# A change to a kernel

A Trainium2 kernel in raw Bass. Each change is traced through the code before it is run; then its result is given, and at the end why.

## The inputs

From the reference program:

~~~python
D_MODEL = 1024
BATCH = 1
SEQ = 512
DEPTH = 1
DEC_BATCH = 8
DEC_SEQ = 8
PAST_LEN = 2048
PAGE_SIZE = 128
R_HEAD_DIM = 64
R_HEADS = D_MODEL // (2 * R_HEAD_DIM)
R_WIDTH = R_HEADS * R_HEAD_DIM
DECAY_LORA = 64
AAA_LORA = 64
GATE_LORA = 128
LNX_EPS = 64e-5
F_HEAD_DIM = 64
F_HEADS = D_MODEL // (2 * F_HEAD_DIM)
F_WIDTH = F_HEADS * F_HEAD_DIM
Q_BLOCK = 128
N_EXPERTS = 64
TOP_K = 6
N_GROUPS = 8
TOPK_GROUPS = 4
EXPERT_FF = 256
SHARED_FF = 256
ROUTED_SCALE = 2.5
NORM_EPS = 1e-6
OFF_R = 0
OFF_K = OFF_R + R_WIDTH
OFF_V = OFF_K + R_WIDTH
OFF_WLO = OFF_V + R_WIDTH
OFF_ALO = OFF_WLO + DECAY_LORA
OFF_GLO = OFF_ALO + AAA_LORA
R_COLS = OFF_GLO + GATE_LORA
OFF_FQ = R_COLS
OFF_FK = OFF_FQ + F_WIDTH
OFF_FV = OFF_FK + F_WIDTH
OFF_FF = OFF_FV + F_WIDTH
OFF_GR = OFF_FF + F_HEADS
OFF_GF = OFF_GR + D_MODEL
IN_COLS = OFF_GF + D_MODEL
kernel_name = 'rwkv7_fox_moe_adaln_step'
F32 = jnp.float32
~~~

The reference program's inputs, by name, type and shape:

~~~text
x_prompt: float32 [1, 512, 1024]
x_sample: float32 [8, 8, 1024]
c_prompt: float32 [1, 1024]
c_sample: float32 [8, 1024]
cache_k: float32 [160, 128, 8, 64]
cache_v: float32 [160, 128, 8, 64]
cache_logf: float32 [160, 128, 8]
page_table: int32 [8, 16]
state_wkv: float32 [8, 8, 64, 64]
state_shift: float32 [8, 1024]
w_ada: float32 [1024, 6144]
b_ada: float32 [6144]
norm1_g: float32 [1024]
w_in: float32 [1024, 5384]
mu_shift: float32 [1792]
w0: float32 [512]
w_w2: float32 [64, 512]
a0: float32 [512]
w_a2: float32 [64, 512]
w_g2: float32 [128, 512]
k_k: float32 [512]
k_a: float32 [512]
r_k: float32 [8, 64]
lnx_w: float32 [512]
lnx_b: float32 [512]
b_f: float32 [8]
w_br_r: float32 [512, 1024]
w_br_f: float32 [512, 1024]
w_out: float32 [1024, 1024]
norm2_g: float32 [1024]
w_router: float32 [1024, 64]
e_bias: float32 [64]
w_exp_gate: float32 [64, 1024, 256]
w_exp_up: float32 [64, 1024, 256]
w_exp_down: float32 [64, 256, 1024]
w_sh_gate: float32 [1024, 256]
w_sh_up: float32 [1024, 256]
w_sh_down: float32 [256, 1024]
normf_g: float32 [1024]
~~~

## The kernel

This version passes the check below. Parts that the changes do not touch are left out, as marked.

~~~python
from contextlib import ExitStack
import numpy as np
import concourse.bass as bass
from concourse import mybir
ALU = mybir.AluOpType
ACT = mybir.ActivationFunctionType
AX = mybir.AxisListType
F32 = mybir.dt.float32
I32 = mybir.dt.int32
U32 = mybir.dt.uint32
D = 1024
DC = D // 128
NP_ = 512
NB = 8
NS = 8
NSM = NB * NS
NT = NP_ + NSM
NTP = NP_ // 128
NTT = NTP + 1
# ... lines 20 to 24 left out
RCH = RC // 128
# ... lines 26 to 31 left out
NE = 64
TOPK = 6
# ... lines 34 to 36 left out
LNX_EPS = 64e-5
DECAY_MAX = float(np.exp(-0.5))
# ... lines 39 to 44 stand in the diff
       'e_bias', 'w_exp_gate', 'w_exp_up', 'w_exp_down', 'w_sh_gate', 'w_sh_up', 'w_sh_down', 'normf_g']
OUTS = [('y_prompt', (1, NP_, D)), ('y_sample', (NB, NS, D)), ('k_prompt', (1, NP_, H, HD)),
# ... lines 47 to 51 left out
def build(nc, t, o):
    ctx = ExitStack()
    with ctx:
        ARENA = 53156
        arena = ctx.enter_context(nc.sbuf_tensor("arena", [128, ARENA], F32))
        psum = ctx.enter_context(nc.psum_tensor("psum", [128, 8, 512], F32))
        def view(off, *dims):
            n = int(np.prod(dims))
            assert off + n <= ARENA, (off, dims)
            a = arena[:, off:off + n]
            if len(dims) == 2:
                a = a.rearrange("p (a b) -> p a b", a=dims[0])
            elif len(dims) == 3:
                a = a.rearrange("p (a b c) -> p a b c", a=dims[0], b=dims[1])
            return a
# ... lines 67 to 71 left out
        def sem(name):
            return ctx.enter_context(nc.semaphore(name))
        def scratch(name, shape, dt=F32):
            return nc.dram_tensor(name, shape, dt).ap()
        ident, ones = take(128), take(128)
        up_incl, up_strict, low_neg, blk64 = take(128), take(128), take(128), take(128)
# ... lines 78 to 99 left out
        CONST = at[0]
# ... lines 101 to 104 left out
        hT = take(DC, NCOL)
        PM = take(RCH, NT)
# ... lines 107 to 112 stand in the diff
        table = view(end0, 132).bitcast(I32)[0:1]
        x_all = view(small0, NTT, D)
        bcast = view(small0 + NTT * D, 2, 2, D)
# ... lines 116 to 119 left out
        QKV0 = PM0 + RCH * NT
# ... lines 121 to 172 left out
        h2 = view(small0 + 2 * 2304, NTT, D)
# ... lines 174 to 180 left out
        def route(*dims):
            a = view(rt[0], *dims)
            rt[0] += int(np.prod(dims))
            assert rt[0] <= PM0 + RCH * NT
            return a
        score, biased, masked = route(NTT, NE), route(NTT, NE), route(NTT, NE)
        top8, gtop, gscore, gmask, gpen = route(NTT, 8, 8), route(NTT, 8), route(NTT, 8), route(NTT, 8), route(NTT, 8)
        gidx_u, gidx = route(NTT * 8).bitcast(U32).rearrange("p (a b) -> p a b", a=NTT), route(NTT, 8)
        geq = route(NTT, 8, 4)
        etop, eidx_u, eidx = route(NTT, 8), route(NTT * 8).bitcast(U32).rearrange("p (a b) -> p a b", a=NTT), route(NTT, 8)
# ... lines 191 to 214 stand in the diff
        wgu = [view(ring0 + 6144 * k, 2, DC, EFF) for k in range(2)]
        wdn = [view(ring0 + 6144 * k + 4096, 2, D) for k in range(2)]
        ye = [view(PM0 + 1024 * k, D) for k in range(2)]
        sile, acte, acteT = [[view(PM0 + 2048 + 256 * (2 * j + k), 256) for k in range(2)] for j in range(3)]
        acteT = [a.rearrange("p (c s) -> p c s", c=2) for a in acteT]
        ykb = [view(ring0 + 6144 * k, TOPK, D) for k in range(2)]
        g2b, nfb = view(small0 + 9728, 2, D), view(small0 + 9728 + 2048, D)
        rho, khat, vT = PM[:, 0:NPAIR], PM[:, NPAIR:2 * NPAIR], PM[:, 2 * NPAIR:3 * NPAIR]
        modD = scratch("modD", (NB + 1, 6 * D))
# ... lines 224 to 230 stand in the diff
                return ada_ps, n + 1
            if n < 10:
# ... lines 233 to 248 left out
        mod_stored, bc_landed = sem("mod_stored"), sem("bc_landed")
        sq1, ms1, sqrt1, h_ready = sem("sq1"), sem("ms1"), sem("sqrt1"), sem("h_ready")
        tr1, ev1 = sem("tr1"), sem("ev1")
# ... lines 252 to 261 left out
        rk_in, rk_ps, t1_ready, e_ready, prep_done = sem("rk_in"), sem("rk_ps"), sem("t1_ready"), sem("e_ready"), sem("prep_done")
# ... lines 263 to 279 left out
        vq_mm, ot_ps, yf_out = sem("vq_mm"), sem("ot_ps"), sem("yf_out")
        brf_landed = sem("brf_landed")
# ... lines 282 to 290 stand in the diff
        y_a = sem("y_a")
        y_stored, idx_g, idx_s = [sem(f"y_stored{k}") for k in range(2)], sem("idx_g"), sem("idx_s")
        yk_landed = [sem(f"yk_landed{k}") for k in range(2)]
        def n_items(eng):
            eng.wait_ge(items_stored, 32)
            return eng.value_load(itemD[0:1, 128:129], min_val=2 * ((NT * TOPK) // 128) - 4, max_val=2 * (NE // 2 + (NT * TOPK) // 128) - 4)
# ... lines 297 to 309 left out
        def _(sp):
            def load(dst, src, s):
                sp.dma_start(dst, src).then_inc(s, 16)
            def store(dst, src, s=out_sem):
                sp.dma_start(dst, src).then_inc(s, 16)
# ... lines 315 to 317 left out
            def weights(n):
                kind, j = blocks[n]
                slot, landed = wring[slot_of[n]], w_landed[slot_of[n]]
# ... lines 321 to 325 left out
                elif kind == "in":
                    a, b = in_cols[j]
                    slot = slot[:, :, 0:b - a]
# ... lines 329 to 333 left out
                elif kind == "shared":
                    slot = slot.rearrange("p c n -> p (c n)")
# ... lines 336 to 342 stand in the diff
            for n in range(3):
                weights(n)
            load(bada, t['b_ada'].rearrange("(a n) -> a n", a=1)[:, 0:2 * D], g_landed)
# ... lines 346 to 380 left out
            for j in range(4, 12):
# ... lines 382 to 385 left out
                if j >= 5:
                    sp.wait_ge(mod_stored, 16 * (j - 4))
# ... lines 388 to 437 left out
            sp.wait_ge(mod_stored, 16 * 8)
# ... lines 439 to 446 left out
            for i in range(NTT):
# ... lines 448 to 462 stand in the diff
                for k, name in enumerate(('w_exp_gate', 'w_exp_up')):
                    load(wgu[u][:, k:k + 1].rearrange("p a c n -> p a (c n)"),
                         t[name][bass.ds(e, 1)].rearrange("e (p c) n -> p e (c n)", c=DC), gu_landed[u])
            def load_down(e, u):
                src = t['w_exp_down'][bass.ds(e, 1)]
                if u == 0:
# ... lines 469 to 480 stand in the diff
                e = expert(i + 2)
                sp.wait_ge(sg_ps, 5 + i + 1)
                load_gate_up(e, 0)
                e1 = expert(i + 1)
                sp.wait_ge(sd_ps, 5 + i)
                load_down(e1, 1)
                e1 = expert(i + 3)
                sp.wait_ge(sg_ps, 5 + i + 2)
                load_gate_up(e1, 1)
                sp.wait_ge(sd_ps, 5 + i + 1)
                load_down(e, 0)
            e = expert(rest + 3)
            sp.wait_ge(sd_ps, 5 + rest + 2)
            load_down(e, 1)
            sp.wait_ge(sd_out, 5 + rest + 4)
# ... lines 496 to 499 left out
            for u in range(2):
                sp.wait_ge(y_stored[u], (rest + 4) * 8)
            for i in range(NTT):
# ... lines 503 to 509 stand in the diff
            sp.wait_ge(h_ready, 10 + NTT)
            store(o['y_sample'].rearrange("b t d -> (b t) d"), x1[0:NSM, NTP, :])
            sp.wait_ge(out_sem, 16 * 38)
        @block.gpsimd
        def _(pool):
# ... lines 515 to 522 left out
            def then(ins):
                n[0] += 1
                ins.then_inc(order_pool, 1)
                pool.wait_ge(order_pool, n[0])
            def select(dst, pattern, base, mult, op=ALU.is_ge, fill=0.0):
                then(pool.affine_select(out=dst, in_=dst, compare_op=op, fill=fill, base=base, pattern=pattern,
                                        channel_multiplier=mult))
            then(pool.memset(ones, 1.0))
            then(pool.memset(ident, 0.0))
            pool.affine_select(out=ident, in_=ident, compare_op=ALU.not_equal, fill=1.0, base=0, pattern=[[-1, 128]],
                               channel_multiplier=1).then_inc(pool_const, 1)
# ... lines 534 to 551 left out
            pool.wait_ge(mod_stored, 16 * 8)
            for i in range(NTT):
                T = tile_rows(i)
                for m in range(levels(i)):
                    for g in range(2):
# ... lines 557 to 564 left out
                        pool.tensor_tensor(ML[g][0:T, :, 0:T], AT[0:T, 4 * g:4 * g + 4, 0:T],
                                           level[0:T, m, 0:T].unsqueeze(1).broadcast_to([T, 4, T]), ALU.mult).then_inc(ml_done, 1)
            pool.wait_ge(par_landed, 16 * 10)
            pool.wait_ge(yr_done, NPAIR)
            pool.indirect_dma_start(lf_pages.rearrange("g s h -> g (s h)"), None, t['cache_logf'].rearrange("n s h -> n (s h)"),
                                    bass.IndirectOffsetOnAxis(page_ids, 0)).then_inc(lf_landed, 16)
            pool.wait_ge(table_landed, 16)
            pool.wait_ge(out_sem, 16 * (1 + NPAIR * NB))
            for q in range(4 * NB):
# ... lines 574 to 576 left out
                for k in range(4):
                    page = pool.value_load(table[:, NPG * b + 4 * g + k:NPG * b + 4 * g + k + 1], min_val=0, max_val=159)
# ... lines 579 to 608 stand in the diff
                pool.tensor_copy(g_idx[u], slots[u][:, bass.ds(item - u, 1)]).then_inc(idx_g, 1)
                pool.wait_ge(idx_g, item + 1)
                if u == 0:
                    pool.indirect_dma_start(hg[0], None, h2D, bass.IndirectOffsetOnAxis(g_idx[0], 0),
                                            bounds_check=item + (NT - 1), oob_is_err=False).then_inc(hg_landed[0], 16)
                else:
                    pool.indirect_dma_start(hg[1][:, 0:512], None, h2D.rearrange("t (s d) -> (t s) d", s=2), bass.IndirectOffsetOnAxis(g_idx[1], 0),
                                            bounds_check=item + (2 * NT - 1), oob_is_err=False).then_inc(hg_landed[1], 16)
            def scatter(item, u, stored):
                if stored is not None:
                    pool.wait_ge(y_stored[u], stored)
                pool.tensor_copy(s_idx[u], slots[u][:, bass.ds(item - u + 1, 1)]).then_inc(idx_s, 1)
                pool.wait_ge(idx_s, item + 1)
                pool.wait_ge(y_a, item + 1)
# ... lines 623 to 632 stand in the diff
            gather(3, 1)
            gather(4, 0)
# ... lines 635 to 645 left out
        def _(act):
            n = [0]
            def then(ins):
                n[0] += 1
                ins.then_inc(order_act, 1)
                act.wait_ge(order_act, n[0])
            signalled = {at_ex.name: 32}
            def done(ins, s):
                signalled[s.name] = signalled.get(s.name, 0) + 1
                ins.then_inc(s, 1)
                act.wait_ge(s, signalled[s.name])
# ... lines 657 to 665 left out
            for i in range(NTT + 1):
                T = tile_rows(i) if i < NTT else NB
                for half in range(2):
                    act.wait_ge(tr1, 2 * i + half + 1)
                    src = psum[:, 2 + 2 * (i % 2) + half, 0:4 * T].rearrange("p (c s) -> p c s", c=4)
                    dst = hT[:, 4 * half:4 * half + 4, :]
                    act.activation(dst[:, :, 128 * i:128 * i + T] if i < NTT else dst[:, :, NT:], src, ACT.Copy).then_inc(ev1, 1)
            act.wait_ge(shift_out, 16 * (NB + 1))
            act.wait_ge(dve_const, 1)
            for m in range(RCH + 2 * NPAIR):
                act.wait_ge(pj_ps, m + 1)
                a, b = psum[:, 2 * (m % 3), 0:NCOL // 2], psum[:, 2 * (m % 3) + 1, 0:NCOL // 2]
                if m < RCH:
# ... lines 679 to 685 left out
                    act.activation(rs[:, :, 0], b[:, SPLIT + NSM:], ACT.Copy).then_inc(pj_out, 1)
                else:
# ... lines 688 to 690 left out
                    act.activation(dst[:, k, NCOL // 2:], b[:, 0:NT - NCOL // 2], ACT.Copy, scale=scale).then_inc(pj_out, 1)
# ... lines 692 to 694 left out
            act.activation(fT[0:H, NCOL // 2:], psum[0:H, 1, 0:NT - NCOL // 2], ACT.Identity, bias=bf_c[0:H, :]).then_inc(f_act, 1)
# ... lines 696 to 714 left out
            def ada_part(j):
# ... lines 716 to 718 left out
                act.activation(part_l[j % 2], psum[:, 6 + j % 2, :], ACT.Copy).then_inc(ada_cp, 1)
            def ada_row(j):
                act.wait_ge(ada_bc, j + 1)
                if j >= 6:
                    act.wait_ge(mod_stored, 16 * (j - 5))
                act.activation(rows_l[j % 2][0:NB + 1], psum[0:NB + 1, 4 + j % 2, :], ACT.Copy).then_inc(ada_rows, 1)
# ... lines 725 to 765 left out
            for i in range(NTT):
# ... lines 767 to 777 left out
                if i < NTP:
                    act.wait_ge(r_ps, i + 1)
                    act.activation(Rb[:, 0::2, :], psum[:, 2, 0:256].rearrange("s (a b) -> s a b", a=NPAIR), ACT.Copy)
                    act.activation(Rb[:, 1::2, :], psum[:, 6, 0:256].rearrange("s (a b) -> s a b", a=NPAIR), ACT.Copy).then_inc(r_out, 1)
                    act.wait_ge(u_ps, i + 1)
                    act.activation(Ub.rearrange("s a b -> s (a b)"), psum[:, 3, :], ACT.Copy).then_inc(u_out, 1)
            for p in range(NPAIR):
                act.wait_ge(st_ps, p + 1)
                act.activation(rho[:, p, 0:512], psum[:, p % 2, :], ACT.Copy).then_inc(st_out, 1)
            act.wait_ge(ro_ps, 1)
            act.activation(ro_sb[:, 0], psum[:, 2, 0:256], ACT.Copy).then_inc(ro_out, 1)
            act.activation(ro_sb[:, 1], psum[:, 3, 0:256], ACT.Copy).then_inc(ro_out, 1)
            act.wait_ge(ro_ps, 1 + 1)
            act.activation(Rb[0:NSM].rearrange("s a b -> s (a b)"), psum[0:NSM, 4, :], ACT.Copy).then_inc(ro_out, 1)
            act.wait_ge(u_ps, NTP + 1)
            act.activation(Ub[0:NSM].rearrange("s a b -> s (a b)"), psum[0:NSM, 3, :], ACT.Copy).then_inc(u_out, 1)
            for q in range(1 + 2 * NPAIR):
                act.wait_ge(w_ps, q + 1)
                dst = prompt_state if q == 0 else (KK if q % 2 else AA)[0:HD, (q - 1) // 2, 0:512]
                act.activation(dst, psum[0:HD, 6 + q % 2, :], ACT.Copy).then_inc(w_out_, 1)
# ... lines 798 to 805 left out
            for j in range(NTP * H):
# ... lines 807 to 812 left out
                if j >= 1:
# ... lines 814 to 817 left out
                    act.activation(PTb[(j - 1) % 2][:, 0:kw], psum[:, 2 + (j - 1) % 2, 0:kw], ACT.Copy).then_inc(at_pt, 1)
            act.wait_ge(at_tp, NTP * H)
            act.activation(PTb[1], psum[:, 3, :], ACT.Copy).then_inc(at_pt, 1)
            def evacuate_keys(j):
# ... lines 822 to 824 left out
                act.activation(KTb[j % 6], psum[:, 0, :], ACT.Copy).then_inc(kte[0], 1)
# ... lines 826 to 829 left out
            def evacuate_probs(a):
                for m in range(5):
# ... lines 832 to 835 left out
                    act.activation(PTs[a % 2].rearrange("s a b -> s (a b)")[0:r, 512 * m:512 * m + w],
                                   psum[0:r, 5 + (5 * a + m) % 2, 0:w], ACT.Copy).then_inc(at_pt, 1)
# ... lines 838 to 861 left out
            for m in range(DC):
                for k in range(2):
# ... lines 864 to 868 left out
                    act.activation(sg[k].rearrange("p (a s) -> p a s", a=2), psum[:, b0:b0 + 2, 0:NT // 2], ACT.Sigmoid).then_inc(mg_sg, 1)
# ... lines 870 to 875 left out
            for i in range(NTT):
                T = tile_rows(i)
                for half in range(2):
                    act.wait_ge(tr1, 12 + 2 * i + half + 1)
                    src = psum[:, 2 * (i % 2) + half, 0:4 * T].rearrange("p (c s) -> p c s", c=4)
                    act.activation(hT[:, 4 * half:4 * half + 4, 128 * i:128 * i + T], src, ACT.Copy).then_inc(ev1, 1)
            act.wait_ge(pool_route, 1)
            for i in range(NTT):
                T = tile_rows(i)
                act.wait_ge(lg_ps, i + 1)
                act.activation(score[0:T, i, :], psum[0:T, 6 + i % 2, 0:NE], ACT.Sigmoid).then_inc(f_act, 1)
            for i in range(NTT):
                T = tile_rows(i)
                act.wait_ge(sg_ps, i + 1)
                if i >= 2:
                    act.wait_ge(sg_mul, i - 1)
                act.activation(sil_s[i % 2][0:T], psum[0:T, 4 + i % 2, 0:EFF], ACT.Silu).then_inc(sg_act, 1)
                act.wait_ge(sg_tr, i + 1)
# ... lines 894 to 899 stand in the diff
                    act.wait_ge(sg_ps, 5 + item - 1)
                if u == 0:
                    act.activation(hgT[0][:, 0:4, :].rearrange("p c s -> p (c s)"), psum[:, 0, :], ACT.Copy).then_inc(ev1, 1)
                else:
                    act.activation(hgT_n[:, 0:2, :].rearrange("p c s -> p (c s)"), psum[:, 0, 0:256], ACT.Copy).then_inc(ev1, 1)
            def silu(item, u, first=False):
                act.wait_ge(sg_ps, 5 + item + 1)
# ... lines 907 to 910 left out
            def turned_act(item, u, first=False):
                act.wait_ge(sg_tr, 5 + item + 1)
                if not first:
                    act.wait_ge(sd_ps, 5 + item - 1)
                n = 256 if u == 0 else 128
                act.activation(acteT[u].rearrange("p c s -> p (c s)")[:, 0:n], psum[:, 4, 0:n], ACT.Copy).then_inc(sg_at, 1)
            def expert_out(item, u, stored=None):
                act.wait_ge(sd_ps, 5 + item + 1)
                if stored is not None:
                    act.wait_ge(y_stored[u], stored)
                n = 128 if u == 0 else 64
                act.activation(ye[u][0:n, 0:512], psum[0:n, 5, :], ACT.Copy).then_inc(y_a, 1)
            rest = n_items(act)
# ... lines 924 to 957 left out
        def _(dve):
            n = [0]
            def then(ins):
                n[0] += 1
                ins.then_inc(order_dve, 1)
                dve.wait_ge(order_dve, n[0])
            signalled = {h_ready.name: NTT, at_oe.name: 16, lf_done.name: 1}
            def done(ins, s):
                signalled[s.name] = signalled.get(s.name, 0) + 1
                ins.then_inc(s, 1)
                dve.wait_ge(s, signalled[s.name])
# ... lines 969 to 1282 left out
            dve.tensor_scalar(rstd, ss, 1.0 / D, EPS, ALU.mult, ALU.add).then_inc(ms1, 1)
            dve.wait_ge(sqrt1, 1 + 1)
            then(dve.reciprocal(rstd, rstd))
            for i in range(NTT):
                r, kind = tile_rows(i), i // NTP
                then(dve.scalar_tensor_tensor(h2p[0:r], x1[0:r, i, :], rstd[0:r, i:i + 1], bc2[0:r, 2, kind, :], ALU.mult, ALU.mult))
# ... lines 1289 to 1306 stand in the diff
            then(dve.tensor_tensor(biased, score, eb, ALU.add))
            for i in range(NTT):
# ... lines 1309 to 1319 left out
            then(dve.tensor_scalar(gpen, gmask, -1.0, BIG, ALU.add, ALU.mult))
            gm = [a.rearrange("p i g -> p (i g)").unsqueeze(2).broadcast_to([128, NTT * 8, 8]) for a in (gmask, gpen)]
# ... lines 1322 to 1327 stand in the diff
            then(dve.tensor_copy(eidx, eidx_u))
            then(dve.tensor_tensor(onehot, iota64.unsqueeze(1).unsqueeze(1).broadcast_to([128, NTT, TOPK, NE]),
                                   eidx[:, :, 0:TOPK].unsqueeze(3).broadcast_to([128, NTT, TOPK, NE]), ALU.is_equal))
            then(dve.tensor_reduce(chosen, onehot.rearrange("p i k e -> p i e k"), AX.X, ALU.add))
            done(dve.tensor_tensor(chosen, chosen, valid[:, 0:NTT].unsqueeze(2).broadcast_to([128, NTT, NE]), ALU.mult), chosen_done)
            then(dve.tensor_tensor(prod, onehot, score.unsqueeze(2).broadcast_to([128, NTT, TOPK, NE]), ALU.mult))
            then(dve.tensor_reduce(wsel, prod, AX.X, ALU.add))
            then(dve.tensor_reduce(wsum[:, 0:NTT], wsel, AX.X, ALU.add))
# ... lines 1336 to 1344 stand in the diff
                then(dve.max(top_key, cmp_i))
                if m < NE // 16 - 1:
                    then(dve.match_replace(cmp_i, top_key, cmp_i, -BIG))
# ... lines 1348 to 1354 stand in the diff
                then(dve.scalar_tensor_tensor(ntile, wide, float(m), ntile, ALU.is_gt, ALU.add))
            then(dve.tensor_tensor(nt2, sel2, ntile.unsqueeze(1).broadcast_to([128, 2, NE]), ALU.mult))
# ... lines 1357 to 1361 left out
                then(dve.tensor_reduce(item_f[:, k:k + 1], cmp_i, AX.X, ALU.add))
            then(dve.tensor_scalar(item_i, item_f, float(NE - 1), None, ALU.min))
# ... lines 1364 to 1370 stand in the diff
            then(dve.tensor_scalar(over, rank, 1.0, None, ALU.is_ge))
            for m in range(2, 5):
                then(dve.scalar_tensor_tensor(over, rank, float(m), over, ALU.is_ge, ALU.add))
            then(dve.tensor_tensor(rank, rank, over, ALU.subtract))
            then(dve.tensor_tensor(over, over, tile_start.unsqueeze(1).broadcast_to([128, NTT, NE]), ALU.add))
            then(dve.tensor_tensor(rank, rank, width_rows.unsqueeze(1).broadcast_to([128, NTT, NE]), ALU.mult))
            then(dve.tensor_tensor(rank, rank, over, ALU.add))
# ... lines 1378 to 1387 stand in the diff
                    dve.wait_ge(sg_ps, 5 + item - 1)
                if u == 0:
# ... lines 1390 to 1398 left out
            def expert_out(item, u, stored=None):
                dve.wait_ge(sd_ps, 5 + item + 1)
                if stored is not None:
                    dve.wait_ge(y_stored[u], stored)
                if u == 0:
                    dve.tensor_copy(ye[0][:, 512:], psum[:, 6, :]).then_inc(sd_out, 1)
                else:
                    dve.tensor_copy(ye[1][64:128, 0:512], psum[64:128, 6, :]).then_inc(sd_out, 1)
            rest = n_items(dve)
# ... lines 1408 to 1428 left out
            for i in range(NTT):
                r, kind = tile_rows(i), i // NTP
                acc, x = h2[0:r, i, :], x1[0:r, i, :]
                dve.wait_ge(yk_landed[i % 2], 16 * (i // 2 + 1))
# ... lines 1433 to 1440 left out
                dve.tensor_scalar(rstd[0:r, i:i + 1], ss[0:r, i:i + 1], 1.0 / D, EPS, ALU.mult, ALU.add).then_inc(ms1, 1)
# ... lines 1442 to 1444 left out
        @block.tensor
# ... lines 1446 to 1452 stand in the diff
                for c in range(DC):
# ... lines 1454 to 1483 left out
            for i in range(NTT + 1):
# ... lines 1485 to 1489 left out
                for c in range(DC):
                    src = x_all[0:T, i, c::DC] if i < NTT else sstate[:, c::DC]
                    ins = pe.transpose(psum[:, 2 + 2 * (i % 2) + c // 4, T * (c % 4):T * (c % 4) + T], src, ident[0:T, 0:T])
                    if c % 4 == 3:
                        ins.then_inc(tr1, 1)
# ... lines 1495 to 1551 left out
            def rk_sum(p):
# ... lines 1553 to 1557 left out
                pe.matmul(psum[:, 1 + 2 * (p % 2), 0:NSM], blk64, BV[:, p, NP_:], start=True, stop=True).then_inc(rk_ps, 1)
# ... lines 1559 to 1781 left out
            rows = [slice(32 * p, 32 * p + 32) for p in range(NPAIR)]
# ... lines 1783 to 1894 left out
            for i in range(NTT):
# ... lines 1896 to 1899 left out
                for c in range(DC):
                    ins = pe.transpose(psum[:, 2 * (i % 2) + c // 4, T * (c % 4):T * (c % 4) + T], h2[0:T, i, 512 * (c // 4) + c % 4:512 * (c // 4) + 512:4], ident[0:T, 0:T])
                    if c % 4 == 3:
                        ins.then_inc(tr1, 1)
            pe.wait_ge(ev1, 12 + 2 * NTT)
            w, wd = landed(26).rearrange("p c n -> p (c n)"), landed(27).rearrange("p c n -> p (c n)")
            for i in range(NTT):
# ... lines 1907 to 1909 left out
                for c in range(DC):
                    ins = pe.matmul(psum[0:T, 6 + i % 2, 0:NE], hT[:, c, 128 * i:128 * i + T], wd[:, 2048 + NE * c:2048 + NE * c + NE],
# ... lines 1912 to 1918 stand in the diff
                for k in range(2):
                    for c in range(DC):
                        ins = pe.matmul(psum[0:T, 4 + i % 2, EFF * k:EFF * k + EFF], hT[:, c, 128 * i:128 * i + T],
                                        w[:, 2048 * k + EFF * c:2048 * k + EFF * c + EFF], start=(c == 0), stop=(c == DC - 1))
                ins.then_inc(sg_ps, 1)
# ... lines 1924 to 1930 left out
                if i >= 2:
                    pe.wait_ge(sd_out, i - 1)
                for half in range(2):
                    for c in range(2):
# ... lines 1935 to 1951 stand in the diff
                    pe.wait_ge(ev1, 22 + item)
                    pe.wait_ge(hx_v, item)
# ... lines 1954 to 1959 left out
                ins.then_inc(tr1, 1)
            def gate_up(item, u, landed, first=False):
# ... lines 1962 to 1977 left out
                ins.then_inc(sg_ps, 1)
# ... lines 1979 to 1988 left out
            def down(item, u, landed, first=False):
                pe.wait_ge(sg_at, 5 + item + 1)
                pe.wait_ge(dn_landed[u], landed)
                if not first:
                    pe.wait_ge(y_a, item)
                    pe.wait_ge(sd_out, 5 + item)
# ... lines 1995 to 1999 left out
                else:
                    act_n = acteT[1].rearrange("p c s -> p (c s)")
                    for c in range(2):
                        for g in range(2):
                            ins = pe.matmul(psum[64 * g:64 * g + 64, 5 + g, :], act_n[:, 64 * c:64 * c + 64], wdn[1][:, c, 512 * g:512 * g + 512],
# ... lines 2005 to 2011 stand in the diff
            gate_up(1, 1, 32, True)
# ... lines 2013 to 2032 left out
    arrays, ins, outs = {}, {}, {}
# ... lines 2034 to 2036 left out
        ins[name] = nc.dram_tensor(f"in_{name}", a.shape, _mybir.dt.from_np(a.dtype), kind="ExternalInput").ap()
# ... lines 2038 to 2042 left out
~~~

## The check

Each version is built for the chip and then run in the instruction-level simulator with its race detector on. The run must end, and the outputs must be finite and agree with the reference within bounds. A version can fail by a data race, a semaphore race, a deadlock, NaN or inf, wrong values, a read of memory that it has not written, or a refusal by the build. The simulator fills memory that was never written with NaN and refuses most reads of bytes that still belong to an earlier tile.

## Change 1, to the kernel above

~~~diff
--- before.py
+++ after.py
@@ -39,6 +39,7 @@
 NITER = NE // 2 + (NT * TOPK) // 128 + 3
 NOWHERE = 100000
 BIG = 1e30
+ROUND = 1.5 * 2.0 ** 23
 INS = ['x_prompt', 'x_sample', 'c_prompt', 'c_sample', 'cache_k', 'cache_v', 'cache_logf', 'page_table',
        'state_wkv', 'state_shift', 'w_ada', 'b_ada', 'norm1_g', 'w_in', 'mu_shift', 'w0', 'w_w2', 'a0', 'w_a2',
        'w_g2', 'k_k', 'k_a', 'r_k', 'lnx_w', 'lnx_b', 'b_f', 'w_br_r', 'w_br_f', 'w_out', 'norm2_g', 'w_router',
@@ -107,6 +108,7 @@
         qT, kT, vtok = take(NPAIR, NT), take(NPAIR, NT), take(NTT, W)
         ring0 = at[0]
         wring = [take(DC, 512) for _ in range(3)]
+        wdown = view(ring0 + 5632, DC, 320)
         small0 = at[0]
         KK, AA, LW, CC, GG, BV = [take(NPAIR, NT) for _ in range(6)]
         end0 = at[0]
@@ -191,24 +193,26 @@
         onehot, prod = route(NTT, TOPK, NE), route(NTT, TOPK, NE)
         chosen, rank, over = route(NTT, NE), route(NTT, NE), route(NTT, NE)
         count, ntile, tile_end, tile_start, cmp_i = route(NE), route(NE), route(NE), route(NE), route(NE)
-        wsum, valid, iota64, ebias = route(8), route(8), route(NE), route(NE)
+        wsum, valid, ebias = route(8), route(8), route(NE)
         posf = route(NTT, TOPK)
         item_f, item_i, n_i, iota_p = route(2), route(2).bitcast(I32), route(1).bitcast(I32), route(1)
         half_p = route(1)
-        fill = route(3 * NITER).bitcast(I32)
+        iota_r, row_of, item_of, payload = route(128), route(NTT * TOPK), route(NTT * TOPK), route(NTT * TOPK)
+        slot_f = prod.rearrange("p i k e -> p (i k e)")[:, 0:4 * NITER].rearrange("p (a i) -> p a i", a=4)
         key, top_key = route(NE), route(8)
         wide, inv_width, width_rows = route(NE), route(NE), route(NE)
         sel2, nt2, end2, start2 = route(2, NE), route(2, NE), route(2, NE), route(2, NE)
         keep = small0 + 3000
         wsel = view(keep, NTT, TOPK)
-        pos_i = view(keep + 30, NTT * TOPK).bitcast(I32)
-        payload = view(keep + 60, NTT * TOPK * 2).bitcast(I32)
+        iota64 = iota_r[:, 0:NE]
+        row_hot = [view(QKV0 + NTT * D + 256 * k, 128) for k in range(8)]
+        item_hot = [view(QKV0 + NTT * D + 256 * k + 128, 2 * NITER) for k in range(8)]
         slots = [view(keep + 120 + 2 * NITER * k, 2 * NITER).bitcast(I32) for k in range(2)]
+        slots3 = [s.rearrange("p (i k) -> p i k", k=2) for s in slots]
         g_idx, s_idx = [view(keep + 400 + 2 * k, 1).bitcast(I32) for k in range(2)], [view(keep + 404 + 2 * k, 1).bitcast(I32) for k in range(2)]
-        slotD = scratch("slotD", (192 * NITER, 2), I32)
         itemD = scratch("itemD", (1, 136), I32)
-        ykD = scratch("ykD", (NT * TOPK, D))
-        hg = [view(CONST + 1024 * k, D) for k in range(2)]
+        ykD = scratch("ykD", (NT * 8, D))
+        hg = [view(small0, D), view(small0 + 3424, D)]
         hgT = [view(CONST + 2048 + 1024 * k, DC, 128) for k in range(2)]
         h2p = view(small0, D)
         hgT_n = hgT[1].rearrange("p c s -> p (c s)")[:, 0:512].rearrange("p (c s) -> p c s", c=4)
@@ -224,7 +228,7 @@
         blocks = [("ada", j) for j in range(4)] + [("in", j) for j in range(8)] + [("ada", j) for j in range(4, 12)] + [
             ("gate", OGR), ("gate", OGF), ("gate", OGR + 512), ("gate", OGF + 512), ("out", 0), ("out", 1), ("shared", 0), ("down", 0)]
         in_cols = [(0, 512), (512, 1024), (1024, 1536), (1536, RC), (OFQ, OFK), (OFK, OFV), (OFV, OFF_), (OFF_, OGR)]
-        slot_of = [0, 1, 2, 0] + [1, 2, 0, 1, 2, 0, 1, 2] + [0, 1] * 4 + [n % 3 for n in range(20, 28)]
+        slot_of = [0, 1, 2, 0] + [1, 2, 0, 1, 2, 0, 1, 2] + [0, 1] * 4 + [n % 3 for n in range(20, 27)] + [1]
         landed_at = [16 * sum(2 if m >= 26 or 12 <= m < 20 else 1 for m in range(n + 1) if slot_of[m] == slot_of[n]) for n in range(28)]
         def block_used(n):
             if n < 4:
@@ -282,9 +286,8 @@
         br_landed, mg_ps, mg_sg, mg_out = sem("br_landed"), sem("mg_ps"), sem("mg_sg"), sem("mg_out")
         xo_ps, x1_done = sem("xo_ps"), sem("x1_done")
         sg_ps, sg_act, sg_mul, sg_tr, sg_at, sd_ps, sd_out = sem("sg_ps"), sem("sg_act"), sem("sg_mul"), sem("sg_tr"), sem("sg_at"), sem("sd_ps"), sem("sd_out")
-        lg_ps, chosen_done, slots_in, tables, slot_filled = sem("lg_ps"), sem("chosen_done"), sem("slots_in"), sem("tables"), sem("slot_filled")
-        slots_wide = sem("slots_wide")
-        slot_set, slots_landed, items_stored, pool_route = sem("slot_set"), sem("slots_landed"), sem("items_stored"), sem("pool_route")
+        lg_ps, chosen_done, slots_in, tables, slots_wide = sem("lg_ps"), sem("chosen_done"), sem("slots_in"), sem("tables"), sem("slots_wide")
+        slot_set, items_stored, pool_route = sem("slot_set"), sem("items_stored"), sem("pool_route")
         hg_landed = [sem(f"hg_landed{k}") for k in range(2)]
         gu_landed, dn_landed = [sem(f"gu_landed{k}") for k in range(2)], [sem(f"dn_landed{k}") for k in range(2)]
         hx_v = sem("hx_v")
@@ -336,7 +339,7 @@
                     load(slot[:, 0:2048].rearrange("p (c n) -> p c n", c=DC), t['w_sh_gate'].rearrange("(p c) n -> p c n", c=DC), landed)
                     slot, src = slot[:, 2048:4096].rearrange("p (c n) -> p c n", c=DC), t['w_sh_up'].rearrange("(p c) n -> p c n", c=DC)
                 elif kind == "down":
-                    slot = slot.rearrange("p c n -> p (c n)")
+                    slot = wdown.rearrange("p c n -> p (c n)")
                     load(slot[:, 2048:2560].rearrange("p (c n) -> p c n", c=DC), t['w_router'].rearrange("(p c) n -> p c n", c=DC), landed)
                     slot, src = slot[:, 0:2048].rearrange("p (c n) -> p c n", c=2), t['w_sh_down'].rearrange("(p c) n -> p c n", c=2)
                 load(slot, src, landed)
@@ -448,15 +451,9 @@
                 sp.wait_ge(h_ready, 5 + i + 1)
                 store(h2D[128 * i:128 * i + tile_rows(i)], h2[0:tile_rows(i), i, :], mod_stored)
             load(ebias, t['e_bias'].rearrange("(a n) -> a n", a=1).broadcast_to([128, NE]), g_landed)
-            sp.wait_ge(pool_route, 1)
-            store(slotD.rearrange("(p i) k -> p (i k)", p=128), fill, slot_filled)
             sp.wait_ge(tables, 1)
             store(itemD[0:1, 0:128].rearrange("a (j u) -> (a j) u", u=2), item_i[0:64], items_stored)
             store(itemD[0:1, 128:129], n_i[0:1, :], items_stored)
-            sp.wait_ge(slot_set, 16 * NTT * TOPK)
-            load(slots[0], slotD[0:128 * NITER].rearrange("(p i) k -> p (i k)", p=128), slots_landed)
-            for k in range(2):
-                load(slots[1][64 * k:64 * k + 64], slotD[128 * NITER:].rearrange("(p i) k -> p (i k)", p=64), slots_landed)
             def expert(item):
                 return sp.value_load(table[:, bass.ds(item, 1)], min_val=0, max_val=NE - 1)
             def load_gate_up(e, u):
@@ -469,12 +466,12 @@
                     load(wdn[0].rearrange("p c n -> p (c n)").unsqueeze(1), src.rearrange("e (p c) n -> p e (c n)", c=2), dn_landed[0])
                 else:
                     load(wdn[1].unsqueeze(1), src.rearrange("e (c p) n -> p e c n", c=2), dn_landed[1])
-            sp.wait_ge(sd_ps, NTT)
             rest = n_items(sp)
             load(table[:, 0:128], itemD[0:1, 0:128], table_landed)
             sp.wait_ge(table_landed, 32)
             e = expert(0)
             load_gate_up(e, 0)
+            sp.wait_ge(sd_ps, NTT)
             load_down(e, 0)
             load_gate_up(expert(1), 1)
             with sp.Fori(0, rest + 2, 2) as i:
@@ -503,7 +500,7 @@
                 r = tile_rows(i)
                 if i >= 2:
                     sp.wait_ge(yr_done, 4 + i - 1)
-                load(ykb[i % 2][0:r], ykD.rearrange("(t k) d -> t k d", k=TOPK)[128 * i:128 * i + r], yk_landed[i % 2])
+                load(ykb[i % 2][0:r], ykD.rearrange("(t k) d -> t k d", k=8)[128 * i:128 * i + r, 0:TOPK], yk_landed[i % 2])
                 if i >= 1:
                     sp.wait_ge(h_ready, 10 + i)
                     store(o['y_prompt'][0, 128 * (i - 1):128 * i], x1[:, i - 1, :])
@@ -579,30 +576,20 @@
                     pool.dma_start(vpage[q % 5][:, k:k + 1, :], t['cache_v'].rearrange("n s h d -> n s (h d)")[bass.ds(page, 1)]
                                    .rearrange("n s c -> s n c")).then_inc(v_landed[q % 5], 16)
             pool.wait_ge(h_ready, 5 + NTT)
-            then(pool.iota(iota64, [[1, NE]], base=0, channel_multiplier=0, allow_small_or_imprecise_dtypes=True))
+            then(pool.iota(iota_r, [[1, 128]], base=0, channel_multiplier=0, allow_small_or_imprecise_dtypes=True))
             then(pool.iota(iota_p, [[1, 1]], base=0, channel_multiplier=1, allow_small_or_imprecise_dtypes=True))
-            then(pool.iota(payload.rearrange("p (i k a) -> p i k a", i=NTT, k=TOPK)[:, :, :, 0:1], [[128, NTT], [0, TOPK], [0, 1]], base=0,
-                           channel_multiplier=1))
-            then(pool.iota(payload.rearrange("p (i k a) -> p i k a", i=NTT, k=TOPK)[:, :, :, 1:2], [[128 * TOPK, NTT], [1, TOPK], [0, 1]], base=0,
-                           channel_multiplier=TOPK))
+            then(pool.iota(payload.rearrange("p (i k) -> p i k", i=NTT), [[128 * 8, NTT], [1, TOPK]], base=-NOWHERE,
+                           channel_multiplier=8, allow_small_or_imprecise_dtypes=True))
             then(pool.memset(half_p[0:64], 0.0))
             then(pool.memset(half_p[64:128], 1.0))
             then(pool.memset(valid, 1.0))
             then(pool.memset(valid[64:128, NTP:NTP + 1], 0.0))
-            then(pool.memset(score.rearrange("p a b -> p (a b)"), 0.5))
-            pool.memset(fill, NOWHERE).then_inc(pool_route, 1)
-            pool.wait_ge(slot_filled, 16)
-            pool.wait_ge(slots_in, 1)
-            for k in range(NTT * TOPK):
-                pool.indirect_dma_start(slotD, bass.IndirectOffsetOnAxis(pos_i[:, k:k + 1], 0), payload[:, 2 * k:2 * k + 2], None,
-                                        bounds_check=192 * NITER - 1, oob_is_err=False).then_inc(slot_set, 16)
-            rest = n_items(pool)
-            pool.wait_ge(slots_landed, 48)
-            pool.wait_ge(slots_wide, 1)
-            pool.wait_ge(sg_ps, NTT)
-            pool.wait_ge(lg_ps, NTT)
+            pool.memset(score.rearrange("p a b -> p (a b)"), 0.5).then_inc(pool_route, 1)
             then(pool.memset(hg[0], 0.0))
             then(pool.memset(hg[1], 0.0))
+            rest = n_items(pool)
+            pool.wait_ge(mod_stored, 16 * 8 + 16 * NTT)
+            pool.wait_ge(slots_wide, 1)
             def gather(item, u, first=False):
                 if not first:
                     pool.wait_ge(tr1, 22 + item - 1)
@@ -623,10 +610,10 @@
                 pool.wait_ge(sd_out, 5 + item + 1)
                 if u == 0:
                     pool.indirect_dma_start(ykD, bass.IndirectOffsetOnAxis(s_idx[0], 0), ye[0], None,
-                                            bounds_check=item + (NT * TOPK - 1), oob_is_err=False).then_inc(y_stored[0], 16)
+                                            bounds_check=item + (NT * 8 - 1), oob_is_err=False).then_inc(y_stored[0], 16)
                 else:
                     pool.indirect_dma_start(ykD.rearrange("t (s d) -> (t s) d", s=2), bass.IndirectOffsetOnAxis(s_idx[1], 0), ye[1][:, 0:512], None,
-                                            bounds_check=item + (2 * NT * TOPK - 1), oob_is_err=False).then_inc(y_stored[1], 16)
+                                            bounds_check=item + (2 * NT * 8 - 1), oob_is_err=False).then_inc(y_stored[1], 16)
             gather(0, 0, True)
             gather(1, 1, True)
             gather(2, 0)
@@ -894,6 +881,12 @@
                 if i >= 2:
                     act.wait_ge(sd_ps, i - 1)
                 act.activation(actT_s[i % 2][:, :, 0:T], psum[:, 6, 0:2 * T].rearrange("p (c s) -> p c s", c=2), ACT.Copy).then_inc(sg_at, 1)
+                act.wait_ge(sd_ps, i + 1)
+                if i == 0:
+                    act.wait_ge(mod_stored, 16 * 8 + 16 * NTT)
+                    act.wait_ge(tr1, 12 + 2 * NTT)
+                act.activation(h2[0:T, i, 0:512], psum[0:T, 0 + 2 * (i % 2), :], ACT.Copy)
+                act.activation(h2[0:T, i, 512:], psum[0:T, 1 + 2 * (i % 2), :], ACT.Copy).then_inc(sd_out, 1)
             def turned_rows(item, u, first=False):
                 act.wait_ge(tr1, 22 + item + 1)
                 if not first:
@@ -1289,18 +1282,12 @@
                 done(dve.tensor_tensor(h2[0:r, i, :].rearrange("t (s p c) -> t p s c", s=2, c=4),
                                        h2p[0:r].rearrange("t (p s c) -> t p s c", s=2, c=4),
                                        bc2[0:r, 1, kind, :].rearrange("t (p s c) -> t p s c", s=2, c=4), ALU.add), h_ready)
-            for i in range(NTT):
+            def shared_product(i):
                 T = tile_rows(i)
                 dve.wait_ge(sg_act, i + 1)
                 if i >= 2:
                     dve.wait_ge(sg_tr, i - 1)
                 dve.tensor_tensor(act_s[i % 2][0:T], sil_s[i % 2][0:T], psum[0:T, 4 + i % 2, EFF:2 * EFF], ALU.mult).then_inc(sg_mul, 1)
-                dve.wait_ge(sd_ps, i + 1)
-                if i == 0:
-                    dve.wait_ge(mod_stored, 16 * 8 + 16 * NTT)
-                    dve.wait_ge(tr1, 12 + 2 * NTT)
-                dve.tensor_copy(h2[0:T, i, 0:512], psum[0:T, 0 + 2 * (i % 2), :])
-                dve.tensor_copy(h2[0:T, i, 512:], psum[0:T, 1 + 2 * (i % 2), :]).then_inc(sd_out, 1)
             dve.wait_ge(f_act, 2 + NTT)
             dve.wait_ge(g_landed, 48)
             eb = ebias.unsqueeze(1).broadcast_to([128, NTT, NE])
@@ -1322,6 +1309,7 @@
             m3 = masked.rearrange("p i (g j) -> p (i g) j", g=8)
             then(dve.tensor_tensor(m3, biased.rearrange("p i (g j) -> p (i g) j", g=8), gm[0], ALU.mult))
             then(dve.tensor_tensor(m3, m3, gm[1], ALU.add))
+            shared_product(0)
             for i in range(NTT):
                 then(dve.max(etop[:, i, :], masked[:, i, :]))
                 then(dve.max_index(eidx_u[:, i, :], etop[:, i, :], masked[:, i, :]))
@@ -1336,9 +1324,10 @@
             then(dve.reciprocal(wsum[:, 0:NTT], wsum[:, 0:NTT]))
             then(dve.tensor_scalar(wsum[:, 0:NTT], wsum[:, 0:NTT], ROUTED_SCALE, None, ALU.mult))
             then(dve.tensor_tensor(wsel, wsel, wsum[:, 0:NTT].unsqueeze(2).broadcast_to([128, NTT, TOPK]), ALU.mult))
+            shared_product(1)
             dve.wait_ge(rk_ps, 4 + 2)
-            then(dve.tensor_copy(count, psum[:, 1, 0:NE]))
-            then(dve.tensor_copy(rank, psum[:, 0, 0:NTT * NE].rearrange("p (i e) -> p i e", i=NTT)))
+            then(dve.tensor_copy(count, psum[:, 7, NTT * NE:NTT * NE + NE]))
+            then(dve.tensor_copy(rank, psum[:, 7, 0:NTT * NE].rearrange("p (i e) -> p i e", i=NTT)))
             then(dve.scalar_tensor_tensor(key, count, float(NE), iota64, ALU.mult, ALU.subtract))
             then(dve.tensor_copy(cmp_i, key))
             for m in range(NE // 16):
@@ -1348,7 +1337,7 @@
             then(dve.tensor_scalar(sel2[:, 0, :], key, top_key[:, 7:8], None, ALU.is_ge))
             then(dve.tensor_scalar(sel2[:, 1, :], sel2[:, 0, :], -1.0, 1.0, ALU.mult, ALU.add))
             then(dve.tensor_scalar(inv_width, sel2[:, 1, :], 1.0 / 128, 1.0 / 128, ALU.mult, ALU.add))
-            then(dve.tensor_scalar(width_rows, sel2[:, 0, :], 64.0 * NITER, 64.0 * NITER, ALU.mult, ALU.add))
+            then(dve.tensor_scalar(width_rows, sel2[:, 0, :], 64.0 * 256, 64.0 * 256, ALU.mult, ALU.add))
             then(dve.tensor_tensor(wide, count, inv_width, ALU.mult))
             then(dve.tensor_scalar(ntile, wide, 0.0, None, ALU.is_gt))
             for m in range(1, 5):
@@ -1364,7 +1353,8 @@
             then(dve.tensor_tensor(item_f[:, 0:1], end2[:, 0, NE - 1:NE], end2[:, 1, NE - 1:NE], ALU.max))
             done(dve.tensor_scalar(n_i, item_f[:, 0:1], -2.0, 2.0, ALU.add, ALU.mult), tables)
             then(dve.tensor_tensor(start2, end2, nt2, ALU.subtract))
-            then(dve.tensor_scalar(start2[:, 1, :], start2[:, 1, :], 128.0 * NITER, None, ALU.add))
+            shared_product(2)
+            then(dve.tensor_scalar(start2[:, 1, :], start2[:, 1, :], float(NITER), None, ALU.add))
             then(dve.tensor_tensor(start2, start2, sel2, ALU.mult))
             then(dve.tensor_tensor(tile_start, start2[:, 0, :], start2[:, 1, :], ALU.add))
             then(dve.tensor_tensor(rank, rank, inv_width.unsqueeze(1).broadcast_to([128, NTT, NE]), ALU.mult))
@@ -1378,10 +1368,30 @@
             then(dve.tensor_tensor(prod, onehot, rank.unsqueeze(2).broadcast_to([128, NTT, TOPK, NE]), ALU.mult))
             then(dve.tensor_reduce(posf, prod, AX.X, ALU.add))
             then(dve.tensor_scalar(valid, valid, -1.0, -float(NOWHERE), ALU.add, ALU.mult))
-            done(dve.tensor_tensor(pos_i.rearrange("p (i k) -> p i k", i=NTT), posf,
-                                   valid[:, 0:NTT].unsqueeze(2).broadcast_to([128, NTT, TOPK]), ALU.add), slots_in)
-            dve.wait_ge(slots_landed, 48)
-            dve.scalar_tensor_tensor(slots[1], slots[1], 2.0, half_p.broadcast_to([128, 2 * NITER]), ALU.mult, ALU.add).then_inc(slots_wide, 1)
+            then(dve.tensor_tensor(posf, posf, valid[:, 0:NTT].unsqueeze(2).broadcast_to([128, NTT, TOPK]), ALU.add))
+            pos = posf.rearrange("p i k -> p (i k)")
+            then(dve.tensor_scalar(row_of, pos, 1.0 / 256, -127.5 / 256, ALU.mult, ALU.add))
+            then(dve.tensor_scalar(row_of, row_of, ROUND, None, ALU.add))
+            then(dve.tensor_scalar(row_of, row_of, ROUND, None, ALU.subtract))
+            then(dve.scalar_tensor_tensor(item_of, row_of, -256.0, pos, ALU.mult, ALU.add))
+            for j in range(NTT * TOPK):
+                if j >= 8:
+                    dve.wait_ge(slot_set, j - 7)
+                if j == 7:
+                    shared_product(3)
+                dve.tensor_scalar(row_hot[j % 8], iota_r, row_of[:, j:j + 1], payload[:, j:j + 1], ALU.is_equal, ALU.mult)
+                dve.tensor_scalar(item_hot[j % 8], iota_r[:, 0:2 * NITER], item_of[:, j:j + 1], None, ALU.is_equal).then_inc(slots_in, 1)
+            dve.wait_ge(slot_set, NTT * TOPK)
+            dve.tensor_scalar(slot_f[:, 0], psum[:, 7, 384:384 + NITER], float(NOWHERE), None, ALU.add)
+            then(dve.tensor_scalar(slot_f[:, 1], psum[:, 5, 0:NITER], float(NOWHERE), None, ALU.add))
+            then(dve.tensor_scalar(slot_f[:, 2:4], slot_f[:, 0:2], 0.125, -0.4375, ALU.mult, ALU.add))
+            then(dve.tensor_scalar(slot_f[:, 2:4], slot_f[:, 2:4], ROUND, None, ALU.add))
+            then(dve.tensor_scalar(slot_f[:, 2:4], slot_f[:, 2:4], ROUND, None, ALU.subtract))
+            for k in range(2):
+                dve.tensor_copy(slots3[0][:, :, 1 - k], slot_f[:, 2 * k])
+                ins = dve.scalar_tensor_tensor(slots3[1][:, :, 1 - k], slot_f[:, 2 * k + 1], 2.0, half_p.broadcast_to([128, NITER]), ALU.mult, ALU.add)
+            ins.then_inc(slots_wide, 1)
+            shared_product(4)
             def turned_rows(item, u, first=False):
                 dve.wait_ge(tr1, 22 + item + 1)
                 if not first:
@@ -1446,7 +1456,7 @@
         def _(pe):
             def landed(n):
                 pe.wait_ge(w_landed[slot_of[n]], landed_at[n])
-                return wring[slot_of[n]]
+                return wring[slot_of[n]] if n < 27 else wdown
             def ada_products(j, bank, one, bias):
                 w = landed(j if j < 4 else 8 + j)
                 pe.matmul(psum[0:32, bank, :], one, bias, start=True, stop=False)
@@ -1912,7 +1922,7 @@
                                     start=(c == 0), stop=(c == DC - 1))
                 ins.then_inc(lg_ps, 1)
             pe.wait_ge(f_act, 2 + NTT)
-            for i in range(NTT):
+            def shared(i):
                 T = tile_rows(i)
                 if i >= 2:
                     pe.wait_ge(sg_mul, i - 1)
@@ -1935,17 +1945,34 @@
                         ins = pe.matmul(psum[0:T, half + 2 * (i % 2), :], actT_s[i % 2][:, c, 0:T],
                                         wd[:, D * c + 512 * half:D * c + 512 * half + 512], start=(c == 0), stop=(c == 1))
                 ins.then_inc(sd_ps, 1)
+            def ranks():
+                pe.wait_ge(chosen_done, 1)
+                for i in range(NTT):
+                    dst = psum[:, 7, NE * i:NE * i + NE]
+                    for j in range(i):
+                        pe.matmul(dst, ones, chosen[:, j, :], start=(j == 0), stop=False)
+                    ins = pe.matmul(dst, up_strict, chosen[:, i, :], start=(i == 0), stop=True)
+                ins.then_inc(rk_ps, 1)
+                for i in range(NTT):
+                    ins = pe.matmul(psum[:, 7, NTT * NE:NTT * NE + NE], ones, chosen[:, i, :], start=(i == 0), stop=(i == NTT - 1))
+                ins.then_inc(rk_ps, 1)
+            def slot_table():
+                for j in range(NTT * TOPK):
+                    pe.wait_ge(slots_in, j + 1)
+                    rows, items, start, stop = row_hot[j % 8], item_hot[j % 8], j == 0, j == NTT * TOPK - 1
+                    pe.matmul(psum[:, 7, 384:384 + NITER], rows, items[:, 0:NITER], start=start, stop=stop)
+                    for k in range(2):
+                        ins = pe.matmul(psum[64 * k:64 * k + 64, 5, 0:NITER], rows[:, 0:64], items[:, NITER:],
+                                        start=start, stop=stop)
+                    ins.then_inc(slot_set, 1)
+            shared(0)
+            shared(1)
+            ranks()
+            shared(2)
+            shared(3)
+            slot_table()
+            shared(4)
             pe.wait_ge(sd_out, NTT)
-            pe.wait_ge(chosen_done, 1)
-            for i in range(NTT):
-                dst = psum[:, 0, NE * i:NE * i + NE]
-                for j in range(i):
-                    pe.matmul(dst, ones, chosen[:, j, :], start=(j == 0), stop=False)
-                ins = pe.matmul(dst, up_strict, chosen[:, i, :], start=(i == 0), stop=True)
-            ins.then_inc(rk_ps, 1)
-            for i in range(NTT):
-                ins = pe.matmul(psum[:, 1, 0:NE], ones, chosen[:, i, :], start=(i == 0), stop=(i == NTT - 1))
-            ins.then_inc(rk_ps, 1)
             def turn_rows(item, u, landed, first=False):
                 pe.wait_ge(hg_landed[u], landed)
                 if not first:
@@ -2005,7 +2032,6 @@
                                             start=(c == 0), stop=(c == 1))
                 ins.then_inc(sd_ps, 1)
             rest = n_items(pe)
-            pe.wait_ge(slots_in, 1)
             turn_rows(0, 0, 16, True)
             gate_up(0, 0, 32, True)
             turn_rows(1, 1, 16)
~~~

### Trace

1. The diff in order.
   - Adds `ROUND`; `wdown` at `ring0 + 5632`.
   - `fill` and `slotD` go. `iota_r`, `row_of`, `item_of`, `payload`, `slot_f`, `row_hot`, `item_hot` and `slots3` come. `ykD` gets 8 rows per token; `hg` moves to `small0` and `small0 + 3424`.
   - `slot_of[27]` becomes 1; `slot_filled` and `slots_landed` go.
   - SP: down weights to `wdown`, slot stores and loads removed, `sd_ps` wait after the first gate/up load, final load takes `0:TOPK` of 8.
   - Pool: new iotas, no slot scatter, earlier `hg` memsets, new waits, wider bounds.
   - ACT evacuates the shared output to `h2`; DVE gets `shared_product(i)`, new slot arithmetic and a 30-trip one-hot loop.
   - PE: `shared`, `ranks` (bank 7), `slot_table` (banks 7 and 5).

2. Spaces. NT = 576, NTT = 5, NITER = 32 + 27 + 3 = 62. The route region loses 64 + 186 = 250 words and gains 128 + 90 = 218, so its assert gets slacker. qT, kT and vtok take 2304 + 2304 + 2560 = 7168 words, ending at `ring0`. `row_hot` and `item_hot` run from 5120 to 5120 + 2048 = 7168; `item_hot` is 124 of 128 words. They fit. The line placing `x1` is left out. Attention, vtok's last reader, precedes `h_ready`.

3. `hg[0]` covers `h2p`. Can the Pool memset overtake DVE's read? Pool waits `h_ready, 5 + NTT`, and `done(..., h_ready)` follows each read of `h2p`, so no. `hg[1]` spans 3424 to 4448; `slots` end at 3000 + 120 + 248 = 3368, index words at 3407, and `h2` begins at 4608. No live printed buffer is hit. Placement of `sil_s`, `act_s`, `actT_s` and `bc2` is left out.

4. Ring. `wdown` is 5632 to 8192, inside slot 1; block 26 is in slot 2, 8192 to 12288. `wgu[0]` is 0 to 4096, slot 0, whose last block is now 24, consumed before routing. So the early `load_gate_up(e, 0)` hits no live weights. `wdn[0]` (4096 to 6144) and `wgu[1]` (6144 to 10240) overlap `wdown` and block 26, and both loads remain behind `sp.wait_ge(sd_ps, NTT)`. `landed_at` recomputes from `slot_of`. The wait that keeps block 27's load behind block 25's use is in left-out lines; nothing printed contradicts it.

5. Deadlock over the interleaving? PE: shared(0), shared(1), ranks, shared(2), shared(3), slot_table, shared(4). DVE: product 0, `chosen_done`, product 1, wait `rk_ps`, product 2, one-hots 0 to 6, product 3, one-hots 7 to 29, slots, product 4.
   - Shared(0) and (1) need products 0 and 1, both before DVE's `rk_ps` wait, and `chosen_done` is earlier still.
   - Shared(3) needs product 3, issued at j = 7, before any `slot_set` wait (first at j = 8, value 1).
   - At j = 8 PE has passed shared(3) and consumes j = 0. At j = 29 DVE waits `slot_set` 22, the completion of j = 21, the previous user of buffer 5.
   - Product 4 waits `sg_act` 5, after slot_table; slot_table needs only earlier one-hots.
   - ACT's `sd_ps, i + 1` precedes silu i + 1, while PE issues shared(i + 1) gate/up without needing that silu. No cycle.

6. PSUM banks. Bank 7 last held logits 1 and 3; PE waits `f_act, 2 + NTT` before shared(0). Ranks use columns 0 to 319, count 320 to 383, slots 384 to 445, all below 512. Does the slot group's `start` harm ranks? The Trainium skill's PSUM page says `first_mm` clears bits, not data, over bank by quadrant; rank groups are closed by then, and DVE copied them before making any one-hot. Bank 5 was shared(3)'s gate/up: silu 3 precedes product 3, and PE needed `sg_mul` for that product to finish shared(3). Its two halves use partitions 0 to 63 and 64 to 127, different quadrants, so both starts coexist. Shared(4) uses banks 4, 6, 0 and 1, while DVE reads 7 and 5. The first expert down write to bank 5 follows DVE's slot reads through `slots_wide`, gather and `hg_landed`.

7. ACT's evacuation. It overwrites `h2` after `mod_stored` 128 + 80 = 208 (the h2D stores) and `tr1` 22 (transposes). The matmul into banks 0 to 3 has signalled `sd_ps`; PE's reuse waits `sd_out, i - 1`. Could ACT and DVE increments of `sd_out` satisfy one wait in two ways? PE waits `sd_out, NTT` before the expert phase, and DVE's first increment needs `sd_ps` 6, so all five of ACT's come first. DVE's final read of `h2` follows ACT through `y_a`, Pool's scatter, `y_stored`, SP and `yk_landed`.

8. Numbers. Wide: rank/128 minus its floor, times 128·256, is 256r; narrow 64·256 likewise. pos = 256r + item, item 0 to 123. `row_of` rounds r + (item - 127.5)/256, between r - 0.498 and r - 0.018, hence r. `item_of` = pos - 256r. Padded tokens add 100000, giving row near 390, matching no iota value. Payload is 1024i + 8p + k - 100000; after adding `NOWHERE`, a hit gives 8t + k and an empty slot 100000. Times 0.125 minus 0.4375: k = 0 gives t - 0.4375, k = 5 gives t + 0.1875, both rounding to t; empty gives 12500, beyond 575 + item. The narrow list doubles and adds the half: 25000 is beyond 1151 + item, 200000 beyond 9215 + item.

9. Layout. `gather` reads column item - u, `scatter` the next. `slots3[..., 1 - k]` puts slot_f 0 and 1 (8t + k) in column 1 and slot_f 2 and 3 (t) in column 0. Narrow items start at offset NITER and `items[:, NITER:]` feeds bank 5 for both partition halves; `half_p` is 0 then 1. This agrees. `ykD` columns 6 and 7 are never written, and the load takes `0:TOPK`.

10. Orders on DVE. `slot_f[:, 0]` carries no increment and is read two instructions later. Is it stale? The neighbouring `then` waits for the following instruction; the Trainium skill's memory page calls the VectorE queue strict FIFO, and its vector page says one intervening DVE op removes the hazard. The first one-hot is covered the same way by the `slots_in` increment on the second. `row_of`, `item_of` and pos each end in `then`.

11. Constants on Pool. `iota_r`, `payload`, `half_p` and `valid` precede `pool_route`; ACT waits on it before the sigmoids, DVE on `f_act`. The gather additionally has `mod_stored` 208 and `slots_wide`. The pointer scalars are both fp32, and each DVE operation has at most one PSUM input.

12. Weighing. No printed line yields a fault. The riskiest new access is slot_table's write to bank 5 after shared(3), closed by `sg_mul` through product 3 at j = 7. Remaining doubt lies in left-out placements and block 27's reload wait. The forecast is a pass.

Verdict before the run: it passes the check (chance of passing: 77 in 100).

### Result

The version passed the check.

## Why change 1 passed

A near version deadlocked:

~~~text
DeadlockException: Deadlock detected!
simulate(): machine quiescent with 14 timeline(s) still parked — deadlock:
  Core 0: PE waits for DVE, DVE waits for PE.
  The program has branches, so an instruction said to be still to come may never run.
  Core 0: PE is stuck at I-13999 (EventSemaphore, just before kernel.py:1938): sg_mul (Sem226) is 3 and must be >= 4. DVE I-8164 (TensorTensor, kernel.py:1290) would add 1, but comes 9 instructions after I-8150, where DVE is stuck; 7 more instructions would add to it.
  Core 0: DVE is stuck at I-8150 (TensorScalarPtr, kernel.py:1382): slot_se
~~~

From that version to this one:

~~~diff
--- before.py
+++ after.py
@@ -1378,11 +1378,11 @@
                 if j >= 8:
                     dve.wait_ge(slot_set, j - 7)
-                if j == 12:
+                if j == 7:
                     shared_product(3)
                 dve.tensor_scalar(row_hot[j % 8], iota_r, row_of[:, j:j + 1], payload[:, j:j + 1], ALU.is_equal, ALU.mult)
                 dve.tensor_scalar(item_hot[j % 8], iota_r[:, 0:2 * NITER], item_of[:, j:j + 1], None, ALU.is_equal).then_inc(slots_in, 1)
             dve.wait_ge(slot_set, NTT * TOPK)
-            found = psum[:, 7, 384:384 + 2 * NITER].rearrange("p (u i) -> p u i", u=2)
-            then(dve.tensor_scalar(slot_f[:, 0:2], found, float(NOWHERE), None, ALU.add))
+            dve.tensor_scalar(slot_f[:, 0], psum[:, 7, 384:384 + NITER], float(NOWHERE), None, ALU.add)
+            then(dve.tensor_scalar(slot_f[:, 1], psum[:, 5, 0:NITER], float(NOWHERE), None, ALU.add))
             then(dve.tensor_scalar(slot_f[:, 2:4], slot_f[:, 0:2], 0.125, -0.4375, ALU.mult, ALU.add))
             then(dve.tensor_scalar(slot_f[:, 2:4], slot_f[:, 2:4], ROUND, None, ALU.add))
@@ -1963,5 +1963,5 @@
                     pe.matmul(psum[:, 7, 384:384 + NITER], rows, items[:, 0:NITER], start=start, stop=stop)
                     for k in range(2):
-                        ins = pe.matmul(psum[64 * k:64 * k + 64, 7, 384 + NITER:384 + 2 * NITER], rows[:, 0:64], items[:, NITER:],
+                        ins = pe.matmul(psum[64 * k:64 * k + 64, 5, 0:NITER], rows[:, 0:64], items[:, NITER:],
                                         start=start, stop=stop)
                     ins.then_inc(slot_set, 1)
~~~

The easiest place to break is the order between `shared_product(3)` and the ring of eight one-hot buffers. PE runs `shared(3)` and then `slot_table()`, and `shared(3)` needs `sg_mul` 4, which only product 3 supplies. DVE's loop first waits on `slot_set` at j = 8 (`j - 7` = 1), and only `slot_table()` raises it. `if j == 7:` issues the product before that wait, so PE can leave `shared(3)` and start consuming.

The near version had `if j == 12:`. DVE blocked on the slot wait before its `row_hot` write, and the product stood further down the same queue. The message says this: `sg_mul` "is 3 and must be >= 4", the TensorTensor that would raise it comes after I-8150, and DVE is stuck at I-8150 on a semaphore cut off as `slot_se`; the loop's own wait before that write, `dve.wait_ge(slot_set, j - 7)`, identifies it as `slot_set`. The rule comes from the code and the message.

The second difference is not tested by the near run, which stopped in `shared(3)` before `slot_table()`. The near version kept both tables in bank 7. There the half-partition `start` at j = 0 would, by the Trainium skill's PSUM page, clear the wide table's written bits, so its j = 1 matmul would overwrite the j = 0 sum. Here the narrow table has `psum[64 * k:64 * k + 64, 5, 0:NITER]`, and its halves lie in separate quadrants.

On a chip. No chip run of this version is shown, and a pass in the simulator leaves that open.

The trace in hindsight. The forecast was right. Step 5 decided it: it put product 3 at j = 7 and the first `slot_set` wait, value 1, at j = 8, the reverse of the order that made the near run's cycle. Step 6 added that bank 5's halves use different quadrants, without saying that bank 7 alone would lose the wide table's first term.

No step's conclusion proved false, but step 8's "row near 390" for padded tokens is loose: the rank term adds r, so the row can reach about 518, which still matches no iota value. The recount agrees: 62 for NITER, 7168 words for qT to vtok, 208 for `mod_stored`, 22 for `tr1`, and buffer 5 for j = 21 and j = 29.

Steps 2, 3 and 4 left doubts on unseen lines: the placement of `x1` and the `sil_s` group, and block 27's reload. The pass settles these for the simulator only.

To carry over. When work another engine waits for is placed inside a loop over a ring of buffers, check that it is issued before the loop's first wait on a semaphore that the same engine raises only afterwards. When two accumulation groups are open together, check that they do not share a PSUM bank and quadrant if both use `start`.
